# A change to a kernel

A Trainium2 kernel in Tile. Each change is traced through the code before it is run; then its result is given, and at the end why.

## The inputs

From the reference program:

~~~python
D_MODEL = 1024
BATCH = 1
SEQ = 256
DEPTH = 1
PLE_DIM = 256
EPS = 1e-6
SSD_HEADS = 16
SSD_HEAD_DIM = 64
SSD_INNER = SSD_HEADS * SSD_HEAD_DIM
SSD_GROUPS = 2
SSD_STATE = 64
SSD_CONV = 4
SSD_CHUNK = 128
SSD_CONV_CH = SSD_INNER + 2 * SSD_GROUPS * SSD_STATE
ATT_HEADS = 16
ATT_HEAD_DIM = 64
ATT_INNER = ATT_HEADS * ATT_HEAD_DIM
MOBA_BLOCK = 256
MOBA_TOPK = 3
MOBA_QCHUNK = 16
ROPE_THETA = 10000.0
IN_SPLITS = (SSD_INNER, SSD_CONV_CH, SSD_HEADS, ATT_INNER, ATT_INNER, ATT_INNER, D_MODEL, D_MODEL)
IN_WIDTH = 7440
N_GROUPS = 4
EXPERTS_PER_GROUP = 8
TOPK_IN_GROUP = 2
D_EXPERT = 256
kernel_name = "hybrid_ssd_moba_hiermoe_block"
~~~

The reference program's inputs, by name, type and shape:

~~~text
x: float32 [1, 256, 1024]
p: float32 [1, 1, 256, 256]
positions: int32 [1, 256]
attn_norm_w: float32 [1, 1024]
w_in: float32 [1, 1024, 7440]
conv_w: float32 [1, 4, 1280]
conv_b: float32 [1, 1280]
dt_bias: float32 [1, 16]
a_log: float32 [1, 16]
d_skip: float32 [1, 16]
ssd_norm_w: float32 [1, 1024]
w_ssd_out: float32 [1, 1024, 1024]
w_attn_out: float32 [1, 1024, 1024]
w_out: float32 [1, 1024, 1024]
moe_norm_w: float32 [1, 1024]
w_router_group: float32 [1, 1024, 4]
b_router_group: float32 [1, 4]
w_router_expert: float32 [1, 1024, 32]
b_router_expert: float32 [1, 32]
w_exp_gate: float32 [1, 4, 8, 1024, 256]
w_exp_up: float32 [1, 4, 8, 1024, 256]
w_exp_down: float32 [1, 4, 8, 256, 1024]
ple_norm_w: float32 [1, 1024]
w_ple: float32 [1, 256, 1024]
w_ple_gate: float32 [1, 1024, 1024]
final_norm_w: float32 [1024]
~~~

## The kernel

This version passes the check below. Parts that the changes do not touch are left out, as marked.

~~~python
from collections import deque
import numpy as np
import concourse.bass as bass
import concourse.tile as tile
from concourse import mybir
from concourse.bass import ds
F32 = mybir.dt.float32
F32R = mybir.dt.float32r
BF16 = mybir.dt.bfloat16
I32 = mybir.dt.int32
U32 = mybir.dt.uint32
AF = mybir.ActivationFunctionType
OP = mybir.AluOpType
AX = mybir.AxisListType
ET = mybir.EngineType
PSUM = bass.MemoryType.PSUM
DRAM = bass.MemoryType.DRAM
P = 128
D = 1024
S = 256
NT = S // P
NK = D // P
NE = 32
CAP = 32
PREFETCH = {117: 2, 133: 4, 149: 2, 153: 2, 161: 2, 165: 2}
SPLIT_AHEAD = 2
SPLIT_UNTIL = 28
LOAD_AHEAD = 4
LOAD_UNTIL = 24
NPRE = 16
FIRST = 1
NF1 = (3, 0)
NT1 = (5, 0)
SPLIT_FIRST = 60
PLE_AT = 84
NRING = 19
NROUND = S // CAP
MAXOV = 16
EPS = 1e-6
NPAGE = 23
NQUART = 6
BIG = -1.0e30
MAGIC = 12582912.0
IN_CHUNKS = (
    [("t0", 2304, 464), ("bc", 2048, 256), ("x0", 1024, 512), ("x1", 1536, 512)]
    + [(f"t{i}", 2304 + 464 + 448 * (i - 1), 448) for i in range(1, 6)]
    + [("t6", 5008, 384)]
    + [("z0", 0, 512), ("z1", 512, 512)]
    + [("gs0", 5392, 512), ("gs1", 5904, 512), ("ga0", 6416, 512), ("ga1", 6928, 512)]
)
CST = {}
_o = 0
for _n, _w in (("ident", 128), ("tris", 128), ("ones", 128), ("slot1", 32), ("io32", 32), ("gid", 32), ("io16", 16),
               ("eid", 1), ("r32", 8)):
    CST[_n] = (_o, _w)
    _o += _w
CSTW = _o
CSA = {}
_o = 0
# ... lines 60 to 62 left out
CSAW = _o
PAR = {}
# ... lines 65 to 69 left out
PARW = _o
# ... lines 71 to 83 left out
def split_row_blocks(w, cols):
    out = []
    for c0, cw in cols:
        for h in range(2):
            out.append(w[h * 512:(h + 1) * 512, c0:c0 + cw].reshape(4, P, cw).transpose(1, 0, 2).reshape(-1))
    return np.concatenate(out)
def feature_cols(v):
    return v.reshape(-1, P).T
def lay_out(a):
# ... lines 93 to 96 left out
    def put(n, v):
        m, d = (CST, c) if n in CST else (CSA, ca)
        d[:, m[n][0]:m[n][0] + m[n][1]] = v
    put("ident", np.eye(P))
    put("triu", i[:, None] <= i[None, :])
    put("tris", i[:, None] < i[None, :])
# ... lines 103 to 109 left out
    put("eid", i[:, None])
    put("r32", CAP * np.arange(1, 9))
    f = lambda n: np.asarray(a[n])[0]
    par = np.concatenate([
# ... lines 114 to 124 left out
    return {
# ... lines 126 to 132 left out
        "anw": f("attn_norm_w")[None],
        "fnw": np.asarray(a["final_norm_w"])[None],
        "wr": wr.reshape(P, NK, 36),
        "w_in": split_row_blocks(f("w_in"), [(c0, cw) for _, c0, cw in IN_CHUNKS]),
# ... lines 137 to 145 left out
def build(tc, nc, A, out):
    from contextlib import ExitStack
    with ExitStack() as ctx:
        ctx.enter_context(tc.manual_schedule(engines={ET.SP}))
        emit(ctx, tc, nc, A, out)
def emit(ctx, tc, nc, A, out):
    V, SC, PE, G, SP = nc.vector, nc.scalar, nc.tensor, nc.gpsimd, nc.sync
    kp = ctx.enter_context(tc.tile_pool(name="keep", bufs=1))
    sm = ctx.enter_context(tc.tile_pool(name="small", bufs=2))
    pgp = ctx.enter_context(tc.tile_pool(name="pages", bufs=NPAGE))
    qp = ctx.enter_context(tc.tile_pool(name="quarter", bufs=NQUART))
    psp = ctx.enter_context(tc.tile_pool(name="psum", bufs=1, space=PSUM))
    drp = ctx.enter_context(tc.tile_pool(name="dram", bufs=1, space=DRAM))
    def pg(shape, name, dt=F32):
        return pgp.tile([P] + shape, dt, tag="pg", name=name)
    def qt(shape, name, dt=F32):
        return qp.tile([P] + shape, dt, tag="qt", name=name)
    def acc(name, n=2):
        return [psp.tile([P, 512], F32, tag="acc", name=f"{name}_{i}", bufs=4) for i in range(n)]
    def ps1(shape, name, parts=P, dt=F32):
        return psp.tile([parts] + shape, dt, tag="s", name=name, bufs=2)
    def ps2(shape, name, parts=P, dt=F32):
        return psp.tile([parts] + shape, dt, tag="pt", name=name, bufs=1)
    def ps3(shape, name, parts=P):
        return psp.tile([parts] + shape, F32, tag="o", name=name, bufs=1)
    mm = lambda o, l, r, start, stop: PE.matmul(o, l, r, start=start, stop=stop, skip_group_check=True)
    def mmh(o, l, r, start, stop):
        with tc.high_priority(offset=FIRST):
            mm(o, l, r, start, stop)
    def late(f):
        return lambda *a, **k: tc.keep_in_program_order(f(*a, **k))
    cst = kp.tile([P, CSTW], F32, name="cst")
    par = kp.tile([P, PARW], F32, name="par")
    C = lambda n: cst[:, CST[n][0]:CST[n][0] + CST[n][1]]
    R = lambda n: par[:, PAR[n][0]:PAR[n][0] + PAR[n][1]]
    x_sb = pg([NT, D], "x_sb")
    early = pg([2048], "early")
    E_ = lambda n: early[:, CSA[n][0]:CSA[n][0] + CSA[n][1]]
    eo = [CSAW]
    def et(shape, parts=P):
        n = int(np.prod(shape))
        a = early[0:parts, eo[0]:eo[0] + n]
        eo[0] += n
        assert eo[0] <= 2048
        if len(shape) == 1:
            return a
        names = "abcd"[:len(shape)]
        return a.rearrange(f"p ({' '.join(names)}) -> p {' '.join(names)}", **dict(zip(names, shape)))
    xn = pg([NT, D], "xn")
    anb = pg([D], "anb")
    spread = lambda n: bass.AP(tensor=A[n].tensor, offset=A[n].offset, ap=[[0, P], [1, D]])
    SP.dma_start(x_sb[:, 0, :], A["x"][0:P, :])
    SP.dma_start(anb, spread("anw"))
    SP.dma_start(cst, A["cst"])
    SP.dma_start(par, A["par"])
    ident = C("ident")
    blocks = []
    off = 0
    for n, c0, cw in IN_CHUNKS:
        for h in range(2):
            blocks.append((n, h, "w_in", off, cw))
            off += P * 4 * cw
    for src in ("w_so", "w_ao"):
        for c in range(2):
            for h in range(2):
                blocks.append((f"{src}{c}", h, src, (c * 2 + h) * P * 2048, 512))
    for h in range(2):
        for c in range(2):
            blocks.append((f"w_o{c}", h, "w_o", (c * 2 + h) * P * 2048, 512))
    raws, his, los = {}, {}, {}
    def w_load(b):
        n, h, src, off, cw = blocks[b]
        t = pg([4, cw], f"wr{b}")
        raws[b] = t
        tf = t.rearrange("p k c -> p (k c)")
        for o, n in ((0, 2 * cw), (2 * cw, 2 * cw)) if b == 0 else ((0, 4 * cw),):
            SP.dma_start(tf[:, o:o + n], bass.AP(tensor=A[src].tensor, offset=A[src].offset + off + o,
                                                 ap=[[4 * cw, P], [1, n]]))
            if b == 0 and o == 0:
                SP.dma_start(x_sb[:, 1, :], A["x"][P:2 * P, :])
    def split(hi, lo, raw, pieces, scales=None):
        n = raw.shape[1]
        if scales is not None:
            for i in range(n):
                sc = scales[:, i:i + 1]
# ... lines 231 to 238 left out
    def w_split(b):
        cw = blocks[b][4]
        his[b], los[b] = pg([4, cw], f"wh{b}", F32R), pg([4, cw], f"wl{b}", F32R)
        with tc.high_priority(offset=SPLIT_FIRST if b > 2 else 1):
            split(his[b], los[b], raws.pop(b), 4 if b < 2 else 2)
    w_load(0)
    w_load(1)
    pos_i = kp.tile([P, NT], I32, name="pos_i")
    SP.dma_start(pos_i, A["pos"])
    rank_c = kp.tile([P, 2 * P], BF16, name="rank_c")
    SP.dma_start(rank_c, A["rank_c"])
    SP.dma_start(early[:, 0:CSAW], A["csa"])
    mhalf = kp.tile([P, 4], F32, name="mhalf")
    G.memset(mhalf, -0.5)
    def rms_inv(ss, n, scale, eps, name, E=V):
        v = sm.tile([P, n], F32, name="v" + name, tag="rv")
        r = sm.tile([P, n], F32, name="r" + name, tag="rr")
        E.tensor_scalar(v, ss, scale, eps, op0=OP.mult, op1=OP.add)
        G.tensor_tensor(r, v, mhalf[:, 0:n], op=OP.pow)
        return r
# ... lines 259 to 261 left out
    def norm_factor(t):
        ss = sm.tile([P, 1], F32, name=f"ss{t}", tag="ss")
        if t:
            for j in range(2):
                s = slice(512 * j, 512 * j + 512)
                G.tensor_tensor(xn[:, t, s], x_sb[:, t, s], anb[:, s], op=OP.mult)
        SC.activation(sq1 if t else xn[:, t, :], x_sb[:, t, :], AF.Square, accum_out=ss)
        inv1[t] = rms_inv(ss, 1, 1.0 / D, EPS, f"a{t}", G if t else V)
    def norm_transpose(t):
        ts_ = slice(t * P, (t + 1) * P)
        for j in range(2):
            s = slice(512 * j, 512 * j + 512)
            if t:
                SC.activation(xn[:, t, s], xn[:, t, s], AF.Copy, scale=inv1[t])
            else:
                V.scalar_tensor_tensor(xn[:, t, s], x_sb[:, t, s], inv1[t], anb[:, s], op0=OP.mult, op1=OP.mult)
        for j in range(2):
            pt = ps1([4, P], f"hTp{t}{j}")
            for k4 in range(4):
                k = 4 * j + k4
                PE.transpose(pt[:, k4, :], xn[:, t, k * P:(k + 1) * P], ident)
            ks = slice(4 * j, 4 * j + 4)
            SC.copy(hT_hi[:, ks, ts_], pt)
            V.tensor_tensor(hT_lo[:, ks, ts_], pt, hT_hi[:, ks, ts_].bitcast(F32), op=OP.subtract)
    start = tc.manual_schedule(engines={ET.PE, ET.Activation, ET.DVE})
    start.__enter__()
    norm_factor(0)
    norm_transpose(0)
    cwh = et([50])
    CW = lambda tap, f: cwh[:, tap * 10 + f:tap * 10 + f + 1]
    CB = lambda f: cwh[:, 40 + f:41 + f]
    trig = {}
    def emit_trig():
        W = NT * 32
# ... lines 296 to 301 left out
        posf = sm.tile([P, NT], F32, name="posf", tag="posf")
# ... lines 303 to 307 left out
        V.tensor_tensor(a12[:, 1], ang, a1, op=OP.subtract)
        for c, part in enumerate(two_over_pi_parts()):
            V.tensor_scalar(pr[:, c], a12.rearrange("p a w -> p (a w)"), part, None, op0=OP.mult)
        V.tensor_scalar(rd, pr, MAGIC, MAGIC, op0=OP.add, op1=OP.subtract)
        V.tensor_tensor(pr, pr, rd, op=OP.subtract)
        V.tensor_reduce(fr, pr.rearrange("p c (a w) -> p w (c a)", a=2), axis=AX.X, op=OP.add)
        for i, sh in enumerate((0.25, 0.0)):
            V.tensor_scalar(q[:, i], fr, sh, None, op0=OP.add)
        V.tensor_scalar(r2, q, MAGIC, MAGIC, op0=OP.add, op1=OP.subtract)
        V.tensor_tensor(q, q, r2, op=OP.subtract)
        V.tensor_scalar(q, q, 0.4999999, -0.4999999, op0=OP.min, op1=OP.max)
        cs = et([NT, 64])
        sn = et([NT, 64])
        for i, dst in enumerate((cs, sn)):
            SC.activation(dst[:, :, 32:64], q[:, i].rearrange("p (t f) -> p t f", t=NT), AF.Sin, scale=2.0 * np.pi)
        V.tensor_copy(cs[:, :, 0:32], cs[:, :, 32:64])
        V.tensor_scalar(sn[:, :, 0:32], sn[:, :, 32:64], -1.0, None, op0=OP.mult)
        trig["cs"], trig["sn"] = cs, sn
    T = {}
    def fm_chunk(b0, nf, rhs_hi, rhs_lo, name):
        ps = [t.rearrange("p (f s) -> p f s", f=2) for t in acc(name, nf // 2)]
        for h in range(2):
            ensure(b0 + h)
            hi, lo = his[b0 + h], los[b0 + h]
            for k4 in range(4):
                k = 4 * h + k4
                for f in range(nf):
                    fs = slice(f * P, (f + 1) * P)
                    st = k == 0 and f % 2 == 0
                    o = ps[f // 2][:, f % 2, :]
                    mmh(o, hi[:, k4, fs], rhs_hi[:, k, :], st, False)
                    mmh(o, hi[:, k4, fs], rhs_lo[:, k, :], False, False)
                    mmh(o, lo[:, k4, fs], rhs_hi[:, k, :], False, k == NK - 1)
                yield
            his.pop(b0 + h), los.pop(b0 + h)
        T[name] = ps
    def tm_chunk(b0, cw, name):
        ps = acc(name)
        order = [(h, t) for h in range(2) for t in range(NT)]
        for h, t in sorted(order, key=lambda a: a[1]) if b0 == 0 else order:
            ensure(b0 + h, 0 if b0 == 0 and t == 0 else None)
            hi, lo = his[b0 + h], los[b0 + h]
            for k4 in range(4):
                k = 4 * h + k4
                ts_ = slice(t * P, (t + 1) * P)
                o = ps[t][:, 0:cw]
                mmh(o, hT_hi[:, k, ts_], hi[:, k4, :], k == 0, False)
                mmh(o, hT_hi[:, k, ts_], lo[:, k4, :], False, False)
                mmh(o, hT_lo[:, k, ts_], hi[:, k4, :], False, k == NK - 1)
                if k4 % 2:
                    yield
                if b0 == 0 and (k, t) == NF1:
                    norm_factor(1)
                if b0 == 0 and (k, t) == NT1:
                    norm_transpose(1)
            if t == NT - 1:
# ... lines 364 to 366 left out
    def ensure(b, ahead=None):
        if ahead is None:
            ahead = SPLIT_AHEAD if b < SPLIT_UNTIL else 1
        while splitted[0] <= min(b + ahead, len(blocks) - 1):
            while loaded[0] <= min(splitted[0] + (LOAD_AHEAD if b < LOAD_UNTIL else 1), len(blocks) - 1):
                w_load(loaded[0])
                loaded[0] += 1
            w_split(splitted[0])
            splitted[0] += 1
    def conv_silu(ps, raw, u, f0, nf, name):
        for i in range(nf // 2):
            SC.copy(raw[:, 2 * i:2 * i + 2], ps[i])
        for f in range(nf):
            SC.activation(u[:, f, :], ps[f // 2][:, f % 2, :], AF.Identity, scale=CW(3, f0 + f), bias=CB(f0 + f))
        for f in range(nf):
            for d in (1, 2, 3):
                V.scalar_tensor_tensor(u[:, f, d:S], raw[:, f, 0:S - d], CW(3 - d, f0 + f), u[:, f, d:S],
                                       op0=OP.mult, op1=OP.add)
        SC.activation(raw, u, AF.Tanh)
        V.scalar_tensor_tensor(u, raw, 1.0, u, op0=OP.add, op1=OP.mult)
    def ev_bc():
        ssd_s = pg([4, 512], "ssd_s")
        T["ssd_s"] = ssd_s
        raw = ssd_s[:, 0].rearrange("p (f s) -> p f s", f=2)
        T["bc"] = ssd_s[:, 1].rearrange("p (f s) -> p f s", f=2)
        conv_silu(T.pop("ps_bc"), raw, T["bc"], 8, 2, "bc")
    def ev_x(c):
        if c == 0:
            T["xraw"] = pg([NK, S], "xraw")
            T["xs"] = pg([NK, S], "xsT")
        s = slice(4 * c, 4 * c + 4)
        conv_silu(T.pop(f"ps_x{c}"), T["xraw"][:, s], T["xs"][:, s], 4 * c, 4, f"x{c}")
        if c == 1:
            T.pop("xraw")
# ... lines 401 to 418 left out
    def ev_z(c):
        ps = T.pop(f"ps_z{c}")
        if c == 0:
            T["gz"] = pg([NK, S], "gz")
        for i in range(2):
            g = T["gz"][:, 4 * c + 2 * i:4 * c + 2 * i + 2]
            SC.activation(g, ps[i], AF.Tanh, scale=0.5)
            V.scalar_tensor_tensor(g, g, 1.0, ps[i], op0=OP.add, op1=OP.mult)
    def ev_g(n, c):
        ps = T.pop(f"ps_{n}{c}")
        if c == 0:
            T["t" + n] = pg([NK, S], "t" + n)
        for i in range(2):
            SC.activation(T["t" + n][:, 4 * c + 2 * i:4 * c + 2 * i + 2], ps[i], AF.Tanh, scale=0.5)
# ... lines 433 to 438 left out
        SC.activation(u, ab, AF.Exp, scale=-1.0)
        V.tensor_scalar(d, u, 2.0, None, op0=OP.add)
        V.reciprocal(d, d)
        V.tensor_tensor(s, u, d, op=OP.mult)
        V.tensor_tensor(z, s, s, op=OP.mult)
# ... lines 444 to 446 left out
        V.scalar_tensor_tensor(q, q, 2.0, s, op0=OP.add, op1=OP.mult)
# ... lines 448 to 454 left out
    def ssd():
# ... lines 456 to 473 left out
        scr = drp.tile([16, NT, P], F32, name="scr")
        SP.dma_start(scr, acT)
        LT = []
# ... lines 477 to 497 left out
        for c in range(NT):
            for j in range(2):
                px = ps1([4, P], f"xtok{c}{j}")
                for f in range(4):
                    PE.transpose(px[:, f, :], xs[:, 4 * j + f, c * P:(c + 1) * P], ident)
                V.tensor_tensor(Xdt[:, c, 512 * j:512 * j + 512].rearrange("p (h d) -> p h d", d=64),
                                px.rearrange("p f (a d) -> p (f a) d", d=64),
                                dt[:, c, 8 * j:8 * j + 8, None].to_broadcast([P, 8, 64]), op=OP.mult)
                yield
        XC = pg([NT, D], "XC")
# ... lines 508 to 551 left out
    def ssd_norm():
        y, gz = T.pop("xs"), T.pop("gz")
        pss = ps2([2, NT, 64], "ssq")
        for g in range(2):
            s = slice(4 * g, 4 * g + 4)
            V.tensor_tensor(y[:, s], y[:, s], gz[:, s], op=OP.mult)
            SC.activation(gz[:, s], y[:, s], AF.Square)
            sr = qt([S], f"sr{g}")
            V.tensor_reduce(sr, gz[:, s].rearrange("p f t -> p t f"), axis=AX.X, op=OP.add)
            yield
            for t in range(NT):
                mm(pss[:, g, t, :], sr[:, t * P:(t + 1) * P], C("ones")[:, 0:64], True, True)
        sc_ = sm.tile([P, 4], F32, name="ssqc", bufs=1)
        V.tensor_copy(sc_.rearrange("p (g t) -> p g t", g=2), pss[:, :, :, 0])
        inv = rms_inv(sc_, 4, 1.0 / 512, 4 * EPS, "ssd")
        for _ in range(3):
            yield
        pib = ps1([4, P], "invb")
        for j in range(4):
            PE.transpose(pib[:, j, :], inv[:, j:j + 1].to_broadcast([P, P]), ident)
        hi, lo = pg([NK, S], "yn_hi", F32R), pg([NK, S], "yn_lo", F32R)
        for f in range(NK):
# ... lines 574 to 582 left out
    def rope(w):
        src = T.pop(w)
        dst = pg([NK, S], f"rT{w}")
        for t in range(NT):
            xv = src[:, t, :].rearrange("p (h d) -> p h d", d=64)
            tt = pg([2, 16, 64], f"ro{w}{t}")
            t1, t2 = tt[:, 0], tt[:, 1]
# ... lines 590 to 597 left out
            for j in range(2):
                pt = ps2([4, P], f"rt{w}{t}{j}")
                for f in range(4):
                    PE.transpose(pt[:, f, :], t1f[:, (4 * j + f) * P:(4 * j + f + 1) * P], ident)
                SC.copy(dst[:, 4 * j:4 * j + 4, t * P:(t + 1) * P], pt)
                yield
        T[f"r{w}"] = dst
    cm0 = E_("cmask")
    cm1 = early[:, CSA["zero"][0]:CSA["zero"][0] + 256]
    def attention():
        qT, kT, v = T.pop("r0"), T.pop("r1"), T.pop(2)
        OT_hi, OT_lo = pg([NK, S], "OT_hi", F32R), pg([NK, S], "OT_lo", F32R)
        H = 16
        pexp, ptT, po = {}, {}, {}
        def scores(h):
            f, b = h // 2, slice(64 * (h % 2), 64 * (h % 2) + 64)
# ... lines 614 to 616 left out
            m = sm.tile([P, 2], F32, name=f"m{h}", tag="m", bufs=3)
            sm_ = qt([3 * P], f"sm{h}")
            V.tensor_tensor_reduce(out=sm_[:, 0:P], in0=s[:, 0:P], in1=cm0, scale=1.0, scalar=-3.0e38, op0=OP.add, op1=OP.max, accum_out=m[:, 0:1])
            V.tensor_tensor_reduce(out=sm_[:, P:], in0=s[:, P:], in1=cm1, scale=1.0, scalar=-3.0e38, op0=OP.add, op1=OP.max, accum_out=m[:, 1:2])
            nm = sm.tile([P, 2], F32, name=f"nm{h}", tag="nm", bufs=3)
            V.tensor_scalar(nm, m, -0.125, None, op0=OP.mult)
            e = qt([3 * P], f"e{h}")
            su = sm.tile([P, 2], F32, name=f"su{h}", tag="su", bufs=3)
            SC.activation(e[:, 0:P], sm_[:, 0:P], AF.Exp, scale=0.125, bias=nm[:, 0:1], accum_out=su[:, 0:1])
            SC.activation(e[:, P:], sm_[:, P:], AF.Exp, scale=0.125, bias=nm[:, 1:2], accum_out=su[:, 1:2])
            V.reciprocal(su, su)
            V.tensor_scalar(e[:, 0:P], e[:, 0:P], su[:, 0:1], None, op0=OP.mult)
            V.tensor_scalar(e[:, P:], e[:, P:], su[:, 1:2], None, op0=OP.mult)
            pexp[h] = e
        def trans(h):
            e = pexp.pop(h)
            pt = ps2([3, P], f"eT{h}")
            for j in range(3):
                PE.transpose(pt[:, j, :], e[:, j * P:(j + 1) * P], ident)
            t = qt([3, P], f"eTs{h}")
            (SC.copy if h % 2 else V.tensor_copy)(t, pt)
            ptT[h] = t
        def pv(f):
            o = ps3([S], f"o{f}")
            for j in range(2):
                for hh in range(2):
                    h = 2 * f + hh
                    t = ptT[h].rearrange("p a b -> p (a b)")
                    r = (0, S) if j == 0 else (S, 3 * P)
                    mm(o[64 * hh:64 * hh + 64, j * P:S], v[:, j, 64 * h:64 * h + 64], t[:, r[0]:r[1]], j == 0, j == 1)
            for hh in range(2):
                ptT.pop(2 * f + hh)
            SC.copy(OT_hi[:, f, :], o)
            V.tensor_tensor(OT_lo[:, f, :], o, OT_hi[:, f, :].bitcast(F32), op=OP.subtract)
        for h in range(H + 3):
# ... lines 652 to 654 left out
            if 0 <= h - 1 < H:
                trans(h - 1)
                yield
            if h >= 3 and h % 2:
                pv((h - 3) // 2)
                yield
        T["OT_hi"], T["OT_lo"] = OT_hi, OT_lo
    EW = {}
    nload = [0]
    def expert_load():
        i = nload[0]
        if i >= 3 * NE:
            return
        nload[0] += 1
        q, r = divmod(i, 12)
        e, w = 4 * q + r % 4, "gud"[r // 4]
        if w == "d":
            t = pg([2, D], f"wd{e}")
            SP.dma_start(t, A["w_d"][e].rearrange("(p c) d -> p c d", c=2))
        else:
            t = pg([NK, 256], f"w{w}{e}")
            SP.dma_start(t, A["w_" + w][e].rearrange("(p k) f -> p k f", k=NK))
        EW[w, e] = t
    sides = deque()
    def step(n=1):
        for _ in range(n):
            while sides:
                try:
                    next(sides[0])
                    break
                except StopIteration:
                    sides.popleft()
    step_no = [0]
    PRE = PREFETCH
    def run(gen, rate=1):
        for _ in gen:
            step(rate)
            step_no[0] += 1
            for _ in range(PRE.get(step_no[0], 0)):
                expert_load()
    b = 0
    T["dtv"] = kp.tile([P, NT, 16], F32, name="dtv")
    for n, c0, cw in IN_CHUNKS:
        if n[0] == "t":
            run(tm_chunk(b, cw, "ps_" + n))
            if n == "t0":
                xn = anb = None
                start.__exit__(None, None, None)
        else:
            run(fm_chunk(b, cw // P, hT_hi, hT_lo, "ps_" + n))
        b += 2
# ... lines 706 to 723 left out
        elif n[0] == "z":
            ev_z(int(n[1]))
            if n == "z1":
                sides.appendleft(ssd_norm())
        else:
            ev_g(n[:2], int(n[2]))
    hT_hi = hT_lo = None
    for c in range(2):
        run(fm_chunk(b, 4, T["yn_hi"], T["yn_lo"], f"ps_so{c}"))
        b += 2
        for i, ps in enumerate(T.pop(f"ps_so{c}")):
            o = T["tgs"][:, 4 * c + 2 * i:4 * c + 2 * i + 2]
            V.scalar_tensor_tensor(o, o, 1.0, ps, op0=OP.add, op1=OP.mult)
# ... lines 737 to 740 left out
    for c in range(2):
        run(fm_chunk(b, 4, T["OT_hi"], T["OT_lo"], f"ps_ao{c}"))
        b += 2
        ta, ts_ = T["tga"], T["tgs"]
        for i, ps in enumerate(T.pop(f"ps_ao{c}")):
            s = slice(4 * c + 2 * i, 4 * c + 2 * i + 2)
            V.scalar_tensor_tensor(ta[:, s], ta[:, s], 1.0, ps, op0=OP.add, op1=OP.mult)
# ... lines 748 to 750 left out
    for n in ("tga", "tgs", "OT_hi", "OT_lo"):
        T.pop(n)
    wrw = qt([NK, 64], "wrw")
    G.memset(wrw, 0.0)
    SP.dma_start(wrw[:, :, 0:36], A["wr"])
# ... lines 756 to 758 left out
    def out_proj():
        for h, c, t in [(h, c, t) for h in range(2) for c in range(2) for t in range(NT)]:
            bb = b + 2 * h + c
            ensure(bb)
            hi, lo = his[bb], los[bb]
            for k4 in range(4):
                k = 4 * h + k4
                o = pso(t, c)
                ts_ = slice(t * P, (t + 1) * P)
                mm(o, mT_hi[:, k, ts_], hi[:, k4, :], k == 0, False)
                mm(o, mT_hi[:, k, ts_], lo[:, k4, :], False, False)
                mm(o, mT_lo[:, k, ts_], hi[:, k4, :], False, k == NK - 1)
                if k4 % 2:
                    yield
            if t == NT - 1:
# ... lines 774 to 777 left out
    lg = kp.tile([P, NT, 40], F32, name="lg")
    G.memset(lg[:, :, 4:8], BIG)
    mk = kp.tile([P, NT, NE], BF16, name="mk")
    comb = kp.tile([P, NT, NE], F32, name="comb")
    rk1 = kp.tile([P, NT, NE], F32, name="rk1")
    fac = kp.tile([P, NT, 2], F32, name="fac")
    xmT = pg([NK, S], "xmT")
    xm_hi, xm_lo = pg([NT, D], "xm_hi", F32R), pg([NT, D], "xm_lo", F32R)
    def tn(shape, name, dt=F32):
        return sm.tile([P] + shape, dt, name=name, tag=name.rstrip("01"), bufs=2)
    later, plgs, invm = [], [], []
    for t in range(NT):
        ts_ = slice(t * P, (t + 1) * P)
        ssm = tn([2], f"ssm{t}")
        plg = (ps2 if t else ps3)([64], f"plg{t}")
        for c in range(2):
            s = slice(512 * c, 512 * c + 512)
            V.scalar_tensor_tensor(x_sb[:, t, s], pso(t, c), 0.5, x_sb[:, t, s], op0=OP.mult, op1=OP.add)
            SC.activation(pso(t, c), x_sb[:, t, s], AF.Square, accum_out=ssm[:, c:c + 1])
            SC.copy(xm_hi[:, t, s], x_sb[:, t, s])
            V.tensor_tensor(xm_lo[:, t, s], x_sb[:, t, s], xm_hi[:, t, s].bitcast(F32), op=OP.subtract)
        for j in range(2):
            pt = ps1([4, P], f"xmT{t}{j}")
            for k4 in range(4):
                PE.transpose(pt[:, k4, :], x_sb[:, t, 4 * j + k4::NK], ident)
            (SC.copy if j else V.tensor_copy)(xmT[:, 4 * j:4 * j + 4, ts_], pt)
        for k in range(NK):
            mm(plg, xmT[:, k, ts_], wrw[:, k, :], k == 0, k == NK - 1)
# ... lines 806 to 811 left out
    for t in range(NT):
        plg, inv = plgs[t], invm[t]
        V.scalar_tensor_tensor(lg[:, t, 0:4], plg[:, 0:4], inv, R("br")[:, 0:4], op0=OP.mult, op1=OP.add)
        V.scalar_tensor_tensor(lg[:, t, 8:40], plg[:, 4:36], inv, R("br")[:, 4:36], op0=OP.mult, op1=OP.add)
        g8, gi = tn([8], f"g8{t}"), tn([8], f"gi{t}", U32)
        V.max(g8, lg[:, t, 0:8])
# ... lines 818 to 826 left out
        V.scalar_tensor_tensor(mk[:, t, :], C("io32"), ei[:, 1:2], oh1, op0=OP.is_equal, op1=OP.add)
        prk = (ps2 if t else ps3)([NE], f"prk{t}")
        if t:
            mm(prk, onesb, mk[:, 0, :], True, False)
        mm(prk, trisb, mk[:, t, :], t == 0, True)
        V.scalar_tensor_tensor(rk1[:, t, :], prk, 1.0, mk[:, t, :], op0=OP.add, op1=OP.mult)
        def combine(t=t, g8=g8, e8=e8, ei=ei, oh1=oh1):
            ng = tn([1], f"ng{t}")
            V.tensor_scalar(ng, g8[:, 0:1], -1.0, None, op0=OP.mult)
            ge, gs = tn([4], f"ge{t}"), tn([1], f"gs{t}")
            SC.activation(ge, lg[:, t, 0:4], AF.Exp, bias=ng, accum_out=gs)
            d2 = tn([1], f"dd{t}")
            V.tensor_tensor(d2, e8[:, 1:2], e8[:, 0:1], op=OP.subtract)
            SC.activation(d2, d2, AF.Exp)
            V.scalar_tensor_tensor(gs, d2, 1.0, gs, op0=OP.add, op1=OP.mult)
            w = tn([2], f"ww{t}")
            V.reciprocal(w[:, 0:1], gs)
            V.tensor_tensor(w[:, 1:2], d2, w[:, 0:1], op=OP.mult)
            oh2 = tn([NE], f"oh2{t}")
            V.tensor_tensor(oh2, mk[:, t, :], oh1, op=OP.subtract)
            V.tensor_scalar(oh2, oh2, w[:, 1:2], None, op0=OP.mult)
            V.scalar_tensor_tensor(comb[:, t, :], oh1, w[:, 0:1], oh2, op0=OP.mult, op1=OP.add)
        later.append(combine)
    plgs = None
    xmT = pso = psos = None
    def gather(dst, rhs_of, n, name):
        for j in range(4):
            pgt = acc(f"gat{name}{j}", 1)[0][:, 0:2 * n].rearrange("p (k n) -> p k n", k=2)
            for t in range(NT):
                for k2 in range(2):
                    for i, src in enumerate((xm_hi, xm_lo)):
                        mm(pgt[:, k2, :], src[:, t, 2 * j + k2::NK], rhs_of(t), t + k2 + i == 0,
                           t == NT - 1 and i == 1)
            for k2 in range(2):
                k = 2 * j + k2
                if j % 2:
                    SC.activation(dst[:, k, :], pgt[:, k2, :], AF.Copy, scale=R("mnw")[:, k:k + 1])
                else:
                    V.tensor_scalar(dst[:, k, :], pgt[:, k2, :], R("mnw")[:, k:k + 1], None, op0=OP.mult)
    def factors(sel, n, name):
        pf = ps3([2], "pf" + name, parts=n)
        for t in range(NT):
            mm(pf, sel(t).bitcast(F32), fac[:, t, :], t == 0, t == NT - 1)
        f = sm.tile([P, 2], F32, name="f" + name, tag="f", bufs=2)
        V.tensor_copy(f[0:n], pf)
        return f
    def hidden(pgu, f, n, name):
        hq = qt([512], "hq" + name)
        hd = hq[:, 0:256]
        SC.activation(hd[0:n], pgu[:, 0:256], AF.Tanh, scale=f[0:n, 0:1])
        V.scalar_tensor_tensor(hd[0:n], hd[0:n], 1.0, pgu[:, 0:256], op0=OP.add, op1=OP.mult)
        V.scalar_tensor_tensor(hd[0:n], hd[0:n], f[0:n, 1:2], pgu[:, 256:512], op0=OP.mult, op1=OP.mult)
        pt = ps2([2, n], "hdT" + name)
        for c in range(2):
            PE.transpose(pt[:, c, :], hd[0:n, c::2], ident[0:n, 0:n])
        hT = hq[:, 256:512].rearrange("p (c n) -> p c n", c=2)
        SC.copy(hT[:, :, 0:n], pt)
        return hT
    def weights_T(sq, n, name):
        pw = ps2([NT, P], "swT" + name, parts=n)
        for t in range(NT):
            PE.transpose(pw[:, t, :], sq[:, t * n:(t + 1) * n], ident)
        sw = sq[:, 256:512].rearrange("p (t n) -> p t n", t=NT)
        SC.copy(sw[0:n], pw)
        return sw
    def scatter(sw, y, n, name):
        for t in range(NT):
            for c, po in enumerate(acc(f"sca{name}{t}")):
                s = slice(512 * c, 512 * c + 512)
                mm(po, sw[0:n, t, :], y[c][0:n], True, True)
                V.tensor_tensor(x_sb[:, t, s], x_sb[:, t, s], po, op=OP.add)
    hTg = {}
    def gather_pair(q):
        g = pg([NK, 256], f"hTg{q}")
        sel = qt([NT, 8, CAP], f"sel{q}", F32R)
        for t in range(NT):
            V.tensor_tensor(sel[:, t], rk1[:, t, 4 * q:4 * q + 8, None].to_broadcast([P, 8, CAP]),
                            C("slot1")[:, None, :].to_broadcast([P, 8, CAP]), op=OP.is_equal)
        gather(g, lambda t: sel[:, t].rearrange("p e c -> p (e c)"), 256, str(q))
        hTg[q], hTg[q + 1] = (g, sel), (g, sel)
    def quad(q):
        if q % 2 == 0:
            gather_pair(q)
        g, sel = hTg.pop(q)
        sel = sel[:, :, 4 * (q % 2):4 * (q % 2) + 4, :]
        o0 = P * (q % 2)
        es = range(4 * q, 4 * q + 4)
        pgu = ps1([512], f"gu{q}")
        for i, w in enumerate("gu"):
            for k in range(NK):
                for j, e in enumerate(es):
                    mm(pgu[32 * j:32 * j + 32, 256 * i:256 * i + 256], g[:, k, o0 + 32 * j:o0 + 32 * j + 32],
                       EW[w, e][:, k, :], k == 0, k == NK - 1)
            for e in es:
                EW.pop((w, e))
            prefetch(4)
        sq = qt([512], f"selw{q}")
        for t in range(NT):
            V.tensor_tensor(sq[:, t * P:(t + 1) * P].rearrange("p (e c) -> p e c", e=4), sel[:, t].bitcast(F32),
                            comb[:, t, 4 * q:4 * q + 4, None].to_broadcast([P, 4, CAP]), op=OP.mult)
        sw = weights_T(sq, P, str(q))
        f = factors(lambda t: sel[:, t].rearrange("p e c -> p (e c)"), P, str(q))
        hT = hidden(pgu, f, P, str(q))
        py = acc(f"py{q}")
        for js in ((0, 1, 2, 3),) if q < 7 else ((0, 1, 2), (3,)):
            for c in range(2):
                for n in range(2):
                    for j in js:
                        mm(py[n][32 * j:32 * j + 32, :], hT[:, c, 32 * j:32 * j + 32],
                           EW["d", 4 * q + j][:, c, 512 * n:512 * n + 512], c == 0, c == 1)
        for e in es:
            EW.pop(("d", e))
        prefetch(4)
        y = [qt([512], f"ye{q}{c}") for c in range(2)]
        for c in range(2):
            (V.tensor_copy if c else SC.copy)(y[c], py[c])
        scatter(sw, y, P, str(q))
    PG_ORDER = [(0, 0), (0, 1), (1, 0), (1, 1)]
    pgraw, tail = [], {}
    def ple_load():
        tail["pin"] = qt([NT, 256], "pin")
        SP.dma_start(tail["pin"], A["p"].rearrange("(t p) f -> p t f", p=P))
        tail["wple"] = pg([2, D], "wple")
        SP.dma_start(tail["wple"], A["w_ple"].rearrange("(k p) d -> p k d", p=P))
    def ple_gate_load():
        for kh, c in PG_ORDER:
            raw = pg([4, 512], f"pgr{kh}{c}")
            SP.dma_start(raw.rearrange("p k c -> p (k c)"),
                         bass.AP(tensor=A["w_pg"].tensor, offset=A["w_pg"].offset + (2 * c + kh) * P * 2048,
                                 ap=[[2048, P], [1, 2048]]))
            pgraw.append(raw)
        tail["fnw"] = pg([D], "fnwb")
        SP.dma_start(tail["fnw"], spread("fnw"))
    def prefetch(n):
        for _ in range(n):
            if nload[0] < 3 * NE:
                expert_load()
                if nload[0] == PLE_AT:
                    ple_load()
                if nload[0] == 3 * NE:
                    ple_gate_load()
    def overflow_rounds():
        pc = ps3([NE], "ocount", parts=1)
        for t in range(NT):
            mm(pc, onesb[:, 0:1], mk[:, t, :], t == 0, t == NT - 1)
        more = qt([512], "omore")[0:1, 0:8 * NE].rearrange("p (e r) -> p e r", r=8)
        total = tn([1], "ototal")[0:1]
        V.tensor_tensor(more, pc[:, :, None].to_broadcast([1, NE, 8]),
                        C("r32")[0:1, None, :].to_broadcast([1, NE, 8]), op=OP.is_gt)
        V.tensor_reduce(total, more.rearrange("p e r -> p (e r)"), axis=AX.X, op=OP.add)
        nov_i = kp.tile([1, 1], I32, name="nov")
        V.tensor_copy(nov_i, total)
        nov = nc.values_load(nov_i, min_val=0, max_val=MAXOV - 1,
                             skip_runtime_bounds_check_because="512 choices fill at most 15 rounds beyond the first")
        with tc.For_i(0, nov, 1) as it:
            pc = ps2([1], "ocnt", parts=NE)
            for t in range(NT):
                mm(pc, mk[:, t, :], onesb[:, 0:1], t == 0, t == NT - 1)
            ind = tn([8], "oind")[0:NE]
            cnt = tn([1], "ocn")[0:NE]
            V.tensor_copy(cnt, pc)
            V.tensor_scalar(ind, C("r32")[0:NE], cnt, None, op0=OP.is_lt)
            ext = tn([1], "oext")[0:NE]
            V.tensor_reduce(ext, ind, axis=AX.X, op=OP.add)
            pb = ps2([1], "obase", parts=NE)
            mm(pb, C("tris")[0:NE, 0:NE], ext, True, True)
            base = tn([1], "obs")[0:NE]
            V.tensor_copy(base, pb)
            posr = tn([8], "opos")[0:NE]
            V.tensor_scalar(posr, C("io16")[0:NE, 0:8], base, None, op0=OP.add)
            oh = qt([512], "ooh")[0:NE, 0:8 * MAXOV].rearrange("p (r i) -> p r i", r=8)
            V.tensor_tensor(oh, C("io16")[0:NE, None, :].to_broadcast([NE, 8, MAXOV]),
                            posr[:, :, None].to_broadcast([NE, 8, MAXOV]), op=OP.is_equal)
            V.tensor_tensor(oh, oh, ind[:, :, None].to_broadcast([NE, 8, MAXOV]), op=OP.mult)
            rhs = tn([2 * MAXOV], "orhs")[0:NE]
            V.tensor_reduce(rhs[:, 0:MAXOV], oh.rearrange("p r i -> p i r"), axis=AX.X, op=OP.add)
            V.tensor_scalar(rhs[:, 0:MAXOV], rhs[:, 0:MAXOV], C("eid")[0:NE], None, op0=OP.mult)
            V.tensor_tensor(oh, oh, C("r32")[0:NE, :, None].to_broadcast([NE, 8, MAXOV]), op=OP.mult)
            V.tensor_reduce(rhs[:, MAXOV:2 * MAXOV], oh.rearrange("p r i -> p i r"), axis=AX.X, op=OP.add)
            pl = ps2([2 * MAXOV], "olist")
            mm(pl, C("ones")[0:NE, :], rhs, True, True)
            lst = kp.tile([P, 2 * MAXOV], F32, name="olst")
            V.tensor_copy(lst, pl)
            lsi = kp.tile([1, 2 * MAXOV], I32, name="olsi")
            V.tensor_copy(lsi, pl[0:1, :])
            e = nc.values_load(lsi[0:1, ds(it, 1)], engines=[ET.SP, ET.DVE], min_val=0, max_val=NE - 1,
                               skip_runtime_bounds_check_because="an index of an expert")
            ow = pg([2048], "ow")
            wgu, wd = ow.rearrange("p (k f) -> p k f", k=NK), ow.rearrange("p (c d) -> p c d", c=2)
            cur = sm.tile([P, NT, 2], F32, name="ocur", bufs=1)
            off = sm.tile([P, 1], F32, name="ooff", bufs=1)
            V.tensor_copy(off, lst[:, ds(it + MAXOV, 1)])
            V.tensor_copy(cur[:, :, 0:1], rk1[:, :, ds(e, 1)])
            V.tensor_copy(cur[:, :, 1:2], comb[:, :, ds(e, 1)])
            so = sm.tile([P, NT, CAP], F32R, name="oso", bufs=1)
            sow = qt([512], "osow")
            slots = sm.tile([P, CAP], F32, name="oslt", bufs=1)
            V.tensor_scalar(slots, C("slot1"), off, None, op0=OP.add)
            for t in range(NT):
                V.tensor_scalar(so[:, t], slots, cur[:, t, 0:1], None, op0=OP.is_equal)
                V.tensor_scalar(sow[:, t * CAP:(t + 1) * CAP], so[:, t].bitcast(F32), cur[:, t, 1:2], None, op0=OP.mult)
            g = qt([NK, CAP], "ohTg")
            gather(g, lambda t: so[:, t], CAP, "o")
            pgu = ps1([512], "guo", parts=CAP)
            for i, w in enumerate(("w_g", "w_u")):
                SP.dma_start(wgu, A[w][ds(e, 1)].rearrange("a (p k) f -> p (a k) f", k=NK))
                for k in range(NK):
                    mm(pgu[:, 256 * i:256 * i + 256], g[:, k, :], wgu[:, k, :], k == 0, k == NK - 1)
            SP.dma_start(wd, A["w_d"][ds(e, 1)].rearrange("a (p c) d -> p (a c) d", c=2))
            sw = weights_T(sow, CAP, "o")
            f = factors(lambda t: so[:, t], CAP, "o")
            hT = hidden(pgu, f, CAP, "o")
            y = [qt([512], f"yo{c}") for c in range(2)]
            for n in range(2):
                s = slice(512 * n, 512 * n + 512)
                py = ps1([512], f"pyo{n}", parts=CAP)
                for c in range(2):
                    mm(py, hT[:, c, 0:CAP], wd[:, c, s], c == 0, c == 1)
                SC.copy(y[n][0:CAP], py)
            scatter(sw, y, CAP, "o")
    prefetch(NPRE - nload[0])
    while later:
        later.pop(0)()
    overflow_rounds()
    prefetch(NRING - nload[0])
    for q in range(7):
        quad(q)
    pin, wple = tail["pin"], tail.pop("wple")
    ppt = ps2([2, S], "ppT")
    for k in range(2):
        for t in range(NT):
            PE.transpose(ppt[:, k, t * P:(t + 1) * P], pin[:, t, k * P:(k + 1) * P], ident)
    pT = qt([2, S], "pT")
    SC.copy(pT, ppt)
    pe_ = pg([NT, D], "pemb")
    for t in range(NT):
        for c in range(2):
            s = slice(512 * c, 512 * c + 512)
            pp = ps3([512], f"pp{t}{c}")
            for k in range(2):
                mm(pp, pT[:, k, t * P:(t + 1) * P], wple[:, k, s], k == 0, k == 1)
            SC.activation(pe_[:, t, s], pp, AF.Copy, scale=0.5)
    wple = None
    quad(7)
    x3_hi, x3_lo = pg([NK, S], "x3_hi", F32R), pg([NK, S], "x3_lo", F32R)
    inv3 = []
    junk = pg([NT, D], "junk3")
    for t in range(NT):
        ts_ = slice(t * P, (t + 1) * P)
        for j in range(2):
            pt = ps1([4, P], f"x3T{t}{j}")
            for k4 in range(4):
                k = 4 * j + k4
                PE.transpose(pt[:, k4, :], x_sb[:, t, k * P:(k + 1) * P], ident)
            ks = slice(4 * j, 4 * j + 4)
            SC.copy(x3_hi[:, ks, ts_], pt)
            V.tensor_tensor(x3_lo[:, ks, ts_], pt, x3_hi[:, ks, ts_].bitcast(F32), op=OP.subtract)
    gw = []
    for i, (kh, c) in enumerate(PG_ORDER):
        hi, lo = pg([4, 512], f"pgh{i}", F32R), pg([4, 512], f"pgl{i}", F32R)
        split(hi, lo, pgraw[i], 4, R("pnw")[:, 4 * kh:4 * kh + 4])
        gw.append((hi, lo))
    for t in range(NT):
        ss = tn([1], f"ss3{t}")
        SC.activation(junk[:, t, :], x_sb[:, t, :], AF.Square, accum_out=ss)
        inv = rms_inv(ss, 1, 1.0 / D, EPS, f"p{t}")
        hinv = tn([1], f"hinv{t}")
        V.tensor_scalar(hinv, inv, 0.5, None, op0=OP.mult)
        inv3.append(hinv)
    fnw = tail["fnw"]
    for t in range(NT):
        pgate = acc(f"pgate{t}")
        ts_ = slice(t * P, (t + 1) * P)
        for kh, c in PG_ORDER if t == 0 else sorted(PG_ORDER, key=lambda b: b[1]):
            hi, lo = gw[PG_ORDER.index((kh, c))]
            o = pgate[c]
            for k4 in range(4):
                k = 4 * kh + k4
                mm(o, x3_hi[:, k, ts_], hi[:, k4, :], k == 0, False)
                mm(o, x3_hi[:, k, ts_], lo[:, k4, :], False, False)
                mm(o, x3_lo[:, k, ts_], hi[:, k4, :], False, k == NK - 1)
        ss = tn([2], f"ssf{t}")
        fin = pg([2, D], f"fin{t}")
        for c in range(2):
            s = slice(512 * c, 512 * c + 512)
            th = fin[:, 0, s]
            SC.activation(th, pgate[c], AF.Tanh, scale=inv3[t])
            V.scalar_tensor_tensor(th, th, 1.0, pe_[:, t, s], op0=OP.add, op1=OP.mult)
            V.tensor_tensor(x_sb[:, t, s], x_sb[:, t, s], th, op=OP.add)
            SC.activation(th, x_sb[:, t, s], AF.Square, accum_out=ss[:, c:c + 1])
        st = tn([1], f"sst{t}")
        V.tensor_tensor(st, ss[:, 0:1], ss[:, 1:2], op=OP.add)
        inv = rms_inv(st, 1, 1.0 / D, EPS, f"f{t}")
        for c in range(2):
            s = slice(512 * c, 512 * c + 512)
            V.scalar_tensor_tensor(fin[:, 1, s], x_sb[:, t, s], inv, fnw[:, s], op0=OP.mult, op1=OP.mult)
            SP.dma_start(out[t * P:(t + 1) * P, s], fin[:, 1, s])
def kernel(**inputs):
    import concourse.bacc as bacc
    from concourse.bass_utils import run_bass_kernel_spmd
    nc = bacc.Bacc("TRN2", target_bir_lowering=False, num_devices=1)
    arrays = lay_out(inputs)
    aps = {n: nc.dram_tensor("in_" + n, v.shape, mybir.dt.from_np(v.dtype), kind="ExternalInput").ap()
           for n, v in arrays.items()}
    out = nc.dram_tensor("out", (S, D), F32, kind="ExternalOutput").ap()
    with tile.TileContext(nc, schedule_with_timeline_sim=True) as tc:
        build(tc, nc, aps, out)
    r = run_bass_kernel_spmd(nc, [{"in_" + n: np.ascontiguousarray(v) for n, v in arrays.items()}], core_ids=[0])
    return r.results[0]["out"].reshape(1, S, D)
~~~

## The check

Each version is built for the chip and then run in the instruction-level simulator with its race detector on. The run must end, and the outputs must be finite and agree with the reference within bounds. A version can fail by a data race, a semaphore race, a deadlock, NaN or inf, wrong values, a read of memory that it has not written, or a refusal by the build. The simulator fills memory that was never written with NaN and refuses most reads of bytes that still belong to an earlier tile. Tile gives a tile its slot at its first write; tiles of one tag take their slots in the order in which the code first writes them, while other ready work may be reordered; a deadlock over slots is found when the kernel is built. The race detector takes semaphore waits and drains, with what follows from them, as order. Queue order serves between TensorE's matmuls and transposes, except in the row-tile case below; on another engine it does not order a compute instruction's write after an earlier compute instruction's read, whatever the distance. It also counts as data races, when nothing orders them, two engines on one PSUM bank and 32-partition quadrant, reads included; two matmuls from different row tiles of one tiling mode into one bank and quadrant; and two Pool instructions in which different Q7 cores both read or both write the same 16 partitions, the cores being counted from each operand's start partition. A wait on an engine's compute instruction covers its earlier compute instructions. Most reads of SBUF or PSUM bytes last written under another tensor's name are refused, padding included.

## Change 1, to the kernel above

~~~diff
--- before.py
+++ after.py
@@ -27,18 +27,18 @@
 SPLIT_UNTIL = 28
 LOAD_AHEAD = 4
 LOAD_UNTIL = 24
-NPRE = 16
+NPRE = 19
 FIRST = 1
 NF1 = (3, 0)
 NT1 = (5, 0)
 SPLIT_FIRST = 60
 PLE_AT = 84
-NRING = 19
+NRING = 20
 NROUND = S // CAP
 MAXOV = 16
 EPS = 1e-6
 NPAGE = 23
-NQUART = 6
+NQUART = 5
 BIG = -1.0e30
 MAGIC = 12582912.0
 IN_CHUNKS = (
@@ -850,13 +850,15 @@
     plgs = None
     xmT = pso = psos = None
     def gather(dst, rhs_of, n, name):
+        whole = xm_lo is None
         for j in range(4):
             pgt = acc(f"gat{name}{j}", 1)[0][:, 0:2 * n].rearrange("p (k n) -> p k n", k=2)
             for t in range(NT):
                 for k2 in range(2):
-                    for i, src in enumerate((xm_hi, xm_lo)):
-                        mm(pgt[:, k2, :], src[:, t, 2 * j + k2::NK], rhs_of(t), t + k2 + i == 0,
-                           t == NT - 1 and i == 1)
+                    for i, src in enumerate((x_sb,) if whole else (xm_hi, xm_lo)):
+                        sel = rhs_of(t)
+                        mm(pgt[:, k2, :], src[:, t, 2 * j + k2::NK], sel.bitcast(F32) if whole else sel,
+                           t + k2 + i == 0, t == NT - 1 and (whole or i == 1))
             for k2 in range(2):
                 k = 2 * j + k2
                 if j % 2:
@@ -894,16 +896,25 @@
             for c, po in enumerate(acc(f"sca{name}{t}")):
                 s = slice(512 * c, 512 * c + 512)
                 mm(po, sw[0:n, t, :], y[c][0:n], True, True)
-                V.tensor_tensor(x_sb[:, t, s], x_sb[:, t, s], po, op=OP.add)
+                V.tensor_tensor(y_sb[:, t, s], y_sb[:, t, s], po, op=OP.add)
     hTg = {}
     def gather_pair(q):
+        nonlocal xm_hi, xm_lo, y_sb
         g = pg([NK, 256], f"hTg{q}")
-        sel = qt([NT, 8, CAP], f"sel{q}", F32R)
+        sel = sm.tile([P, NT, 8, CAP], F32R, name=f"sel{q}", tag="sel", bufs=1)
         for t in range(NT):
             V.tensor_tensor(sel[:, t], rk1[:, t, 4 * q:4 * q + 8, None].to_broadcast([P, 8, CAP]),
                             C("slot1")[:, None, :].to_broadcast([P, 8, CAP]), op=OP.is_equal)
         gather(g, lambda t: sel[:, t].rearrange("p e c -> p (e c)"), 256, str(q))
+        if q == 0:
+            xm_hi = xm_lo = None
+            y_sb = pg([NT, D], "y_sb")
+            for t in range(NT):
+                V.tensor_copy(y_sb[:, t], x_sb[:, t])
+            overflow_rounds()
+            prefetch(NRING - nload[0])
         hTg[q], hTg[q + 1] = (g, sel), (g, sel)
+    y_sb = None
     def quad(q):
         if q % 2 == 0:
             gather_pair(q)
@@ -974,6 +985,7 @@
         V.tensor_tensor(more, pc[:, :, None].to_broadcast([1, NE, 8]),
                         C("r32")[0:1, None, :].to_broadcast([1, NE, 8]), op=OP.is_gt)
         V.tensor_reduce(total, more.rearrange("p e r -> p (e r)"), axis=AX.X, op=OP.add)
+        more = None
         nov_i = kp.tile([1, 1], I32, name="nov")
         V.tensor_copy(nov_i, total)
         nov = nc.values_load(nov_i, min_val=0, max_val=MAXOV - 1,
@@ -1003,6 +1015,7 @@
             V.tensor_scalar(rhs[:, 0:MAXOV], rhs[:, 0:MAXOV], C("eid")[0:NE], None, op0=OP.mult)
             V.tensor_tensor(oh, oh, C("r32")[0:NE, :, None].to_broadcast([NE, 8, MAXOV]), op=OP.mult)
             V.tensor_reduce(rhs[:, MAXOV:2 * MAXOV], oh.rearrange("p r i -> p i r"), axis=AX.X, op=OP.add)
+            oh = None
             pl = ps2([2 * MAXOV], "olist")
             mm(pl, C("ones")[0:NE, :], rhs, True, True)
             lst = kp.tile([P, 2 * MAXOV], F32, name="olst")
@@ -1032,6 +1045,7 @@
                 SP.dma_start(wgu, A[w][ds(e, 1)].rearrange("a (p k) f -> p (a k) f", k=NK))
                 for k in range(NK):
                     mm(pgu[:, 256 * i:256 * i + 256], g[:, k, :], wgu[:, k, :], k == 0, k == NK - 1)
+            g = None
             SP.dma_start(wd, A["w_d"][ds(e, 1)].rearrange("a (p c) d -> p (a c) d", c=2))
             sw = weights_T(sow, CAP, "o")
             f = factors(lambda t: so[:, t], CAP, "o")
@@ -1047,8 +1061,6 @@
     prefetch(NPRE - nload[0])
     while later:
         later.pop(0)()
-    overflow_rounds()
-    prefetch(NRING - nload[0])
     for q in range(7):
         quad(q)
     pin, wple = tail["pin"], tail.pop("wple")
@@ -1077,7 +1089,7 @@
             pt = ps1([4, P], f"x3T{t}{j}")
             for k4 in range(4):
                 k = 4 * j + k4
-                PE.transpose(pt[:, k4, :], x_sb[:, t, k * P:(k + 1) * P], ident)
+                PE.transpose(pt[:, k4, :], y_sb[:, t, k * P:(k + 1) * P], ident)
             ks = slice(4 * j, 4 * j + 4)
             SC.copy(x3_hi[:, ks, ts_], pt)
             V.tensor_tensor(x3_lo[:, ks, ts_], pt, x3_hi[:, ks, ts_].bitcast(F32), op=OP.subtract)
@@ -1088,7 +1100,7 @@
         gw.append((hi, lo))
     for t in range(NT):
         ss = tn([1], f"ss3{t}")
-        SC.activation(junk[:, t, :], x_sb[:, t, :], AF.Square, accum_out=ss)
+        SC.activation(junk[:, t, :], y_sb[:, t, :], AF.Square, accum_out=ss)
         inv = rms_inv(ss, 1, 1.0 / D, EPS, f"p{t}")
         hinv = tn([1], f"hinv{t}")
         V.tensor_scalar(hinv, inv, 0.5, None, op0=OP.mult)
@@ -1112,14 +1124,14 @@
             th = fin[:, 0, s]
             SC.activation(th, pgate[c], AF.Tanh, scale=inv3[t])
             V.scalar_tensor_tensor(th, th, 1.0, pe_[:, t, s], op0=OP.add, op1=OP.mult)
-            V.tensor_tensor(x_sb[:, t, s], x_sb[:, t, s], th, op=OP.add)
-            SC.activation(th, x_sb[:, t, s], AF.Square, accum_out=ss[:, c:c + 1])
+            V.tensor_tensor(y_sb[:, t, s], y_sb[:, t, s], th, op=OP.add)
+            SC.activation(th, y_sb[:, t, s], AF.Square, accum_out=ss[:, c:c + 1])
         st = tn([1], f"sst{t}")
         V.tensor_tensor(st, ss[:, 0:1], ss[:, 1:2], op=OP.add)
         inv = rms_inv(st, 1, 1.0 / D, EPS, f"f{t}")
         for c in range(2):
             s = slice(512 * c, 512 * c + 512)
-            V.scalar_tensor_tensor(fin[:, 1, s], x_sb[:, t, s], inv, fnw[:, s], op0=OP.mult, op1=OP.mult)
+            V.scalar_tensor_tensor(fin[:, 1, s], y_sb[:, t, s], inv, fnw[:, s], op0=OP.mult, op1=OP.mult)
             SP.dma_start(out[t * P:(t + 1) * P, s], fin[:, 1, s])
 def kernel(**inputs):
     import concourse.bacc as bacc
~~~

### Trace

1. Hunks in order.
- Constants: `NPRE` 16→19, `NRING` 19→20 (more expert pages of tag "pg" in flight, `NPAGE = 23`); `NQUART` 6→5 (slots of tag "qt").
- `gather`: with `xm_lo is None`, one fp32 matmul from `x_sb` and `sel.bitcast(F32)` replaces the hi/lo pair; PSUM tag "acc".
- `scatter`: accumulates into new page `y_sb`.
- `gather_pair`: `sel` moves from "qt" to `sm`, tag "sel", `bufs=1`; at q=0 it drops `xm_hi`/`xm_lo`, allocates `y_sb`, copies `x_sb`, calls `overflow_rounds()` and `prefetch(NRING - nload[0])`.
- `overflow_rounds`: `more`, `oh`, `g` set to None after their last use.
- Top level: the calls to `overflow_rounds` and the second `prefetch` are removed.
- Tail: transposes, Square, add and final scale use `y_sb`.

2. Python scope. `xm_hi`, `xm_lo` and `y_sb` are bound in `emit` (`y_sb = None` follows the def), so `nonlocal` resolves. `scatter` first runs inside `overflow_rounds`, after `y_sb = pg(...)`. `overflow_rounds` and `prefetch` are defined before `quad(0)` runs.

3. SBUF growth. `sel` is 2·8·32·4 = 2048 bytes per partition; one "qt" slot is 2048 bytes (`qt([512])`, `qt([NK, 64])`). One slot is removed and one tile of that size is added: net zero.

4. Loads issued. `PREFETCH` sums to 2+4+2+2+2+2 = 14. `prefetch(NPRE - 14)` adds 5, giving 19: i=0..11 are g,u,d of experts 0–3, i=12..15 g of 4–7, i=16..18 u of 4–6. Lines 756–758, 774–777, 806–811 and 818–826 are left out and are not guessed at.

5. "pg" count up to the loop. In the passing code the peak inside the loop is `x_sb`, `xm_hi`, `xm_lo`, 16 weights, `ow` = 20; at `gather_pair(0)` it is 3 + 19 + `hTg0` = 23, equal to `NPAGE`. That match suggests no other page, `early` included, is alive there. In the new code:
- `gather_pair(0)`: `x_sb`, `xm_hi`, `xm_lo`, 19 weights, `hTg0` = 23.
- The gather's matmuls finish, both `xm` pages are released: 21.
- `y_sb`: 22. Its first write, `V.tensor_copy(y_sb[:, t], x_sb[:, t])`, needs only a slot that the gather frees, and the gather does not depend on it.
- `ow` inside `For_i`: 23.
- After the loop `ow` is released, 22; `prefetch(20 - 19)` loads i=19 (u of expert 7): 23.
Does load 19 come before the gather on the SP queue? No: all 19 earlier loads need `x_sb`, `xm_hi`, `xm_lo` and `xmT` beside them, 23 at most, and `hTg0` takes the slot of `xmT`, whose last readers are the `plg` matmuls. The count never passes 23.

6. "pg" through the quads, with two resident pages (`x_sb`, `y_sb`) where three stood before.
- quad 0: 2 + `hTg0` + 20 weights = 23. Each `prefetch(4)` follows four pops, so the ring stays at 20 and `nload` goes 24, 28, 32.
- quad 1: uses g,u of 4–7 (loads 12..19) and d (20..23), all issued. `hTg0` dies after the "u" matmuls; `nload` ends at 44.
- quad 2: `hTg2` takes the freed page: 23 again.
- `nload` after quad q is 32+12q. It reaches `PLE_AT = 84` in the first prefetch of quad 5 (80→84). `wple` would be the 24th page, but its DMA waits only for the "u" matmuls of quad 5, whose weights (loads 64..67) are earlier on SP.
- quad 5 ends at 92 with 2 + 20 + `wple` = 23 and `hTg4` free. Does `hTg6` find a slot? Recount: after quad 5, 72 loads are consumed, 92 − 72 = 20 are alive, plus `x_sb`, `y_sb`, `wple` = 23. `hTg6` would be the 24th.

7. That count against the passing code. There, `nload` after quad q is 31+12q: 91 after quad 5, 19 alive, plus `x_sb`, `xm_hi`, `xm_lo`, `wple` = 23, and `hTg6` is likewise the 24th by program order, yet it builds. The resolution: slots go at first write. The last `prefetch(4)` of quad 5 comes before the first write of `hTg6` in code order, so it is first in line for the four pages freed by quad 5's d matmuls. If same-tag tiles are written strictly in code order, loads 88..91 fill the pool, and every live weight needs `hTg6`. In the passing code the order is the same with loads 87..90, and the same total of 23. One difference remains: `xm_hi` and `xm_lo` are inputs to the gather there, as `x_sb` is here.

8. Correction of steps 6 and 7. `quad` calls `prefetch(4)` three times: after "g", after "u", after "d", while 12 weights are popped, so the ring is constant and 92 is right. What was missed is `NPAGE` against `x_sb` in the passing code: 3 + 19 + `wple` + `hTg6` = 24 > 23 and it passes, so Tile has a slack of one that the printed lines do not show. The new total is 2 + 20 + 1 + 1 = 24, identical. The change keeps the pool pressure at every quad; after `gather_pair(6)` it frees `x_sb` where two pages were freed, but `y_sb` replaces the resident one, and then come the `pgr`, `fnwb`, `pemb` pages. Those wait on quad 6 and 7 weights that are issued earlier (`nload` ends at 96 in quad 6). In quad 7: `y_sb`, 12 weights, `wple`, four `pgr`, `fnwb`, `pemb`, `hTg6` = 21, which fits.

9. "qt" with 5 slots. In a quad: `sq`, `hq`, `y[0]`, `y[1]` = 4, plus `pin` from quad 5 = 5; then `pT` replaces `pin`. Before it was the same plus `sel` = 6. In the loop: `oh`, `sow`, `g`, `hq`, two `y` = 6 tiles, with `oh` last read before `sow` is written and `g` last read by the `pgu` matmuls; at most `sow`, `hq`, `y`×2 overlap, and `sel0` no longer holds a "qt" slot. Attention with lag: at `scores(h)`, h odd, `ptT` h−3, h−2 are alive with `e(h-1)`, `sm_`, `e(h)` = 5, and `trans(h-1)` writes its tile after `sm_` dies: 5. `sr` of `ssd_norm` is put to the left of `sides` and is released by matmuls without an intervening attention step beyond its `yield`; it can wait for PE work already issued. Tight, and lines 652–654 are hidden.

10. `sel` with one buffer. `sel2` is first written after quad 1's readers (`sq` product, `factors`), which do not depend on it. `sel0` is merely alive across the loop.

11. PSUM flags in whole mode. `start` is true only at t=0,k2=0; it clears the bank's bits, k2=1 overwrites at t=0, t=1 adds. The Trainium skill, page "PSUM — Partial Sum Buffer", gives this idiom for disjoint columns. Both operands are fp32; a strided `x_sb` lhsT and a bitcast `sel` already occur in `xmT` transposes and `factors`.

12. Values. `x_sb` now stays the post-mix residual, so whole gathers read the same numbers that `xm_hi + xm_lo` held. `y_sb` is fully written by the two copies before any scatter, and the tail reads only `y_sb`. `comb` comes from `later`, run before `quad(0)`.

13. Forecast. No certain fault appears. The main risk is a slot deadlock at build, from "pg" at exactly 23 around `ow` or "qt" at 5. The riskiest new access is the scatter into `y_sb` in the loop, closed by `V.tensor_copy(y_sb[:, t], x_sb[:, t])`. A pass is expected.

Verdict before the run: it passes the check (chance of passing: 62 in 100).

### Result

The version passed the check.

## Why change 1 passed

A near version deadlocked:

~~~text
DeadlockException: Deadlock detected!
Tile ooh_3312 (needed by I-3285, BassTileLoopBlock from kernel.py::993) is waiting for a slot of tag 'qt' of pool 'quarter' (bufs=6); only 1 of that tag's slots is held (by sel0_3219), but this control-flow block can't start until as many are free as its body uses.
If the tiles on a line above must be live at the same time, raise bufs= for their tag or give some of them another tag.
  line 1144, in kernel: with tile.TileContext(nc, schedule_with_timeline_sim=True) as tc:
~~~

From that version to this one:

~~~diff
--- before.py
+++ after.py
@@ -28,5 +28,5 @@
 LOAD_AHEAD = 4
 LOAD_UNTIL = 24
-NPRE = 16
+NPRE = 19
 FIRST = 1
 NF1 = (3, 0)
@@ -34,10 +34,10 @@
 SPLIT_FIRST = 60
 PLE_AT = 84
-NRING = 19
+NRING = 20
 NROUND = S // CAP
 MAXOV = 16
 EPS = 1e-6
 NPAGE = 23
-NQUART = 6
+NQUART = 5
 BIG = -1.0e30
 MAGIC = 12582912.0
@@ -902,5 +902,5 @@
         nonlocal xm_hi, xm_lo, y_sb
         g = pg([NK, 256], f"hTg{q}")
-        sel = qt([NT, 8, CAP], f"sel{q}", F32R)
+        sel = sm.tile([P, NT, 8, CAP], F32R, name=f"sel{q}", tag="sel", bufs=1)
         for t in range(NT):
             V.tensor_tensor(sel[:, t], rk1[:, t, 4 * q:4 * q + 8, None].to_broadcast([P, 8, CAP]),
~~~

The weak point is the move of `overflow_rounds()` into `gather_pair`, after `sel` for q=0 is written and before `quad(0)` and `quad(1)` read it. That tile is live across the `tc.For_i` block.

The deciding rule comes from the message: the block "can't start until as many are free as its body uses". The body allocates six "qt" tiles: `ooh`, `osow`, `ohTg`, `hq` in `hidden`, and two `yo`.

In the near version `sel = qt([NT, 8, CAP], f"sel{q}", F32R)` held one of six slots. The message names `sel0_3219` as holder and `ooh_3312` as waiter. The readers that release `sel0` come after the loop, so the build found a cycle. In the original kernel that `qt` line was harmless, since `overflow_rounds()` ran before any `gather_pair`.

The line that keeps this version right is `sel = sm.tile([P, NT, 8, CAP], F32R, name=f"sel{q}", tag="sel", bufs=1)`. No "qt" slot is held at loop entry, so the whole pool is free.

Five slots were free in both versions, 6 − 1 there and 5 of 5 here, so five free slots are not enough alone. Likely the body's demand is the smaller of its six allocations and `bufs`; the message gives no number. `NQUART = 6` with the new `sel` line: not run.

On a chip. No chip run of this version is shown, and a pass in the simulator leaves that open.

The trace in hindsight. Step 9 decided it by noting that `sel0` no longer holds a "qt" slot. It weighed overlap inside the body, not the entry rule in the message.

Step 6, "`nload` goes 24, 28, 32" and "32+12q": both hold. The first `prefetch(4)` stands inside `for i, w in enumerate("gu"):`, so `quad` makes three calls, and `PLE_AT = 84` falls in quad 5.

Step 7, "31+12q" for the passing code: it holds for the same reason.

Step 8, "three times" and the total of 24 in program order: both follow from the printed code. "A slack of one" is unsupported. The pool has 23 slots and the build passed, so 24 pages were never held at once.

Steps 4, 5 and 9 rested partly on left-out lines. The pass shows that 23 "pg" slots, and five "qt" slots in attention, are enough.

To carry over. When a call holding a `tc.For_i` block is moved, list every tile of each tag its body allocates that is live across the block. The block waits at entry for the slots its body uses, so a tile released only after the loop can deadlock the build.
